# A change to a kernel

A Trainium2 kernel in raw Bass. Each change is traced through the code before it is run; then its result is given, and at the end why.

## The inputs

From the reference program:

~~~python
D_MODEL = 1024
BATCH = 1
SEQ = 256
DEPTH = 1
GRID_W = 64
CTX_LEN = 256
N_HEADS = 4
D_KEY = D_MODEL // 2
D_VAL = D_MODEL
HEAD_K = D_KEY // N_HEADS
HEAD_V = D_VAL // N_HEADS
DECAY_RANK = 16
DECAY_TAU = 16.0
CHUNK = 64
D_CONV = D_MODEL
CONV_W = 3
D_FF = ((-(-8 * D_MODEL // 3)) + 255) // 256 * 256
EPS = 1e-6
IN_SPLITS = (D_KEY, D_KEY, D_VAL, D_VAL, 2 * DECAY_RANK, D_CONV, D_CONV, D_CONV, D_MODEL, D_MODEL)
N_IN = sum(IN_SPLITS)
Q_BLOCK = 128
D_FF_2 = 2816
FFN_RES_WEIGHT = 0.5
ADA_SUBLAYERS = 3
ADA_WIDTH = ADA_SUBLAYERS * 3 * D_MODEL
MLA_HEADS = 8
MLA_Q_RANK = 256
MLA_KV_RANK = 128
MLA_NOPE = 64
MLA_ROPE = 32
MLA_V = 64
ROPE_THETA = 10000.0
CA_HEADS = 8
CA_HEAD_DIM = 64
CA_LEFT_CHUNKS = 8
CA_BAND = CA_LEFT_CHUNKS + 1
MAX_REL_DIST = 256
CA_WIDTH = CA_HEADS * CA_HEAD_DIM
MLA_OUT_WIDTH = MLA_HEADS * MLA_V
W_IN_COLS = MLA_Q_RANK + MLA_KV_RANK + MLA_ROPE + 3 * CA_WIDTH + 2 * D_MODEL
NEG_INF = -1e30
_drawn_inputs = setup_inputs
def setup_inputs(seed=0):
    out = dict(first_inputs(seed))
    for name, value in second_inputs(seed + 1).items():
        if name != "x":
            out[name + "_2"] = value
    return out
def setup_inputs(seed=0):
    import zlib
    import numpy as np
    out = dict(_drawn_inputs(seed))
    spreads = {}
    factors = {'ctx': 2.909,
     'c_ctx': 4.092,
     'b_ada': 4.261,
     'g_mix': 6.292,
     'w_dec_up': 3.168,
     'b_dec': 38.377,
     'g_head': 64.0,
     'g_ffn': 29.118,
     'g_final': 2.794,
     'mla_q_norm_2': 8.0,
     'mla_kv_norm_2': 3.252,
     'rel_bias_2': 4.617,
     'ffn2_norm_2': 3.999}
    for name, (base, spread) in spreads.items():
        noise = np.random.default_rng([zlib.crc32(name.encode()), seed]).standard_normal(out[name].shape)
        drawn = base * np.exp(spread * noise) if base else spread * noise
        out[name] = __import__('jax').numpy.asarray(drawn.astype(out[name].dtype))
    for name, factor in factors.items():
        out[name] = (out[name] * factor).astype(out[name].dtype)
    return out
~~~

## The kernel

This version passes the check below. Parts that the changes do not touch are left out, as marked.

~~~python
import math
from contextlib import ExitStack
import concourse.bass as bass
from concourse import mybir
F32 = mybir.dt.float32
F32R = mybir.dt.float32r
U32 = mybir.dt.uint32
I32 = mybir.dt.int32
ALU = mybir.AluOpType
ACT = mybir.ActivationFunctionType
AX = mybir.AxisListType
P = 128
# ... lines 13 to 15 left out
KD = D // P
# ... lines 17 to 22 left out
NF = DFF // 256
# ... lines 24 to 29 left out
UC = 256
# ... lines 31 to 42 left out
BASE_FFN = [N1, N1 + NFF, N1 + 2 * NFF + N2]
# ... lines 44 to 46 left out
U_K, U_V, U_Q, U_CB = (P1.index((s, 0)) for s in ("k", "v", "q", "cb"))
TOKEN_MAJOR = ("v", "g", "mix_out", "ql", "kl", "cv", "out2")
def unit_banks(base, plan):
    banks, held, before = [], {}, []
    for n, (kind, m) in enumerate(plan):
        if n == 0:
            b = [0, 7] if kind == "dd" else [0]
        elif kind in DUAL:
            b = [4, 7] if n % 2 == 0 else [5, 6]
        elif kind in ("uq", "ukv"):
            b = [0, 1, 2, 3]
        elif kind in ("bra", "brb"):
            b = [4, 5] if m % 2 == 0 else [6, 7]
        else:
            b = [4 + n % 2]
        before.append(sorted({held[x] for x in b if x in held}))
        for x in b:
            held[x] = n
        banks.append(b)
    return banks, before
BANKS1, BEFORE1 = unit_banks(0, P1)
BANKS2, BEFORE2 = unit_banks(0, P2)
DVE_EVACS = ("ch", "g", "gla_out", "mix_out", "bra", "brb", "out2")
def evac_counts(plan, start_act, start_dve):
    a, v, out = start_act, start_dve, []
    for kind, _ in plan:
        if kind in DVE_EVACS:
            v += 1
            out.append(("dve", v))
        else:
            a += 1
            out.append(("act", a))
    return out, a, v
EV1, A1, V1 = evac_counts(P1, 0, 0)
EV2, _, _ = evac_counts(P2, A1, V1)
JOBS = []
for _kind in ("mla", "ca"):
    JOBS += [(_kind, 0, (0, 2, 4, 6)), (_kind, 0, (1, 3, 5, 7))]
    JOBS += [(_kind, 1, hs) for hs in ((0, 2), (1, 3), (4, 6), (5, 7))]
NJ = len(JOBS)
ADA = []
for _blk, _col in ((0, 2), (0, 3), (0, 4), (0, 5),
                   (1, 0), (1, 1), (1, 2), (1, 3), (1, 4),
                   (1, 5), (1, 6), (1, 7),
                   (1, 8)):
    ADA += [(_blk, _col * D + 256 * n) for n in range(4)]
# ... lines 93 to 102 stand in the diff
GATE_UNITS = [0, 12, 24, 36, 48]
NORM_UNITS = {2: (4, 8), 3: (16, 20), 4: (28, 32), 5: (40, 44)}
VEC = {"g_mix": 0, "g_ffn": 8, "ffn1_norm_2": 16, "mix_norm_2": 24, "ffn2_norm_2": 32,
       "b_dec": 40, "w_conv": 48, "mla_q_norm_2": 72, "mla_kv_norm_2": 74}
NVEC = 75
PARTIAL = {2: 0, 5: 2}
BROWS = 48 + 72
ADA2_STEP = [1, 3, 5, 7]
def build(nc, a, out):
    with ExitStack() as ctx:
        def sb(name, shape, dt=F32):
            return ctx.enter_context(nc.sbuf_tensor(name, shape, dt))
        def sem(name):
            return ctx.enter_context(nc.semaphore(name))
        X = sb("X", [P, TT, D])
        raw = [sb(f"raw{i}", [P, KD * UC]) for i in range(RING)]
        whi = [sb(f"whi{i}", [P, KD * UC], F32R) for i in range(RING)]
        wlo = [sb(f"wlo{i}", [P, KD * UC], F32R) for i in range(RING)]
        ada_raw = sb("ada_raw", [P, KD, UC])
        A_both = sb("A_both", [P, KD, 2, T], F32R)
        A_hi, A_lo = A_both[:, :, 0, :], A_both[:, :, 1, :]
        B_hi = sb("B_hi", [P, KD, T], F32R)
        B_lo = sb("B_lo", [P, KD, T], F32R)
        KB = 256
        arena = sb("arena", [P, 87 * KB])
        ones = sb("ones", [P, P])
        twin = [ctx.enter_context(nc.psum_tensor(f"twin{i}", [P, 2, 512], F32)) for i in range(4)]
        bank = [twin[i // 2][:, i % 2, :] for i in range(8)]
        def at(kb, words):
            return arena[:, int(kb * KB):int(kb * KB) + words]
        def at3(kb, *shape):
            n = math.prod(shape)
            v = at(kb, n)
            if len(shape) == 2:
                return v.rearrange("p (a b) -> p a b", a=shape[0])
            if len(shape) == 3:
                return v.rearrange("p (a b c) -> p a b c", a=shape[0], b=shape[1])
            return v
        ident = at(85, P)
        small = int(85.5 * KB)
        used = [0]
# ... lines 144 to 162 left out
        cos, sin = trig.rearrange("p (s t r) -> p s t r", s=2, t=TT)[:, 0], \
            trig.rearrange("p (s t r) -> p s t r", s=2, t=TT)[:, 1]
        alpha = trig.rearrange("p (g h c) -> p g h c", g=8, h=2)
        acc = at(0, 20 * UC)
        GR = at(20, D)
        ada0 = [at3(8 * j, KD, UC) for j in range(8)]
        ctxX = at3(64, TT, D)
        craw = at3(81, 3, KD)
        vrows = at(82, P)
        brows = at(82.5, P)
        arow = ada_raw[0:2, :, :].rearrange("p a b -> p (a b)")
        ddT = arena[0:2 * RANK, 20 * KB:22 * KB].rearrange("p (s t) -> p s t", s=2)
        v_l = at3(24, TT, D)
        on = v_l
        v_c = at3(32, TT, D)
        sigb = at3(32, KD, T)
        qT1 = at3(40, H1, T)
        kT1 = at3(44, H1, T)
        siga = at3(40, KD, T)
        kTc = at3(48, H1, T)
        Eb = [at(52 + 2 * g, 512) for g in range(4)]
        Lb = [at(60 + 2 * g, 512) for g in range(4)]
        Qb = [at(12 + 2 * g, 512) for g in range(4)]
        k_tokc = [at3(52 + 2 * g, TT, 2, P) for g in range(4)]
        k_tok = [at3(kb, TT, 2, P) for kb in (48, 50, 44, 46)]
        scT = [at3(68 + 2 * x, TT, 2, P) for x in range(2)]
        later_S = [[at(kb, 512) for kb in kbs] for kbs in ((32, 34, 36), (38, 8, 10))]
        Mc, Ml = [at(81, 512), at(68, 512)], [at(83, 512), at(70, 512)]
        Xr = at3(52, TT, D)
        msk64 = at(72, 512)
        ones256 = at(74, 256)
        causal = [at(75, P), at(75.5, P)]
        ghb = at(76, HV)
        wdec = arena[0:2 * RANK, 77 * KB:81 * KB].rearrange("p (d n) -> p d n", d=2)
        T0, T1 = at(81, 512), at(83, 512)
        yT = X[:, :, :].rearrange("p t d -> p (t d)").rearrange("p (k t) -> p k t", k=KD)
        Xf = X[:, :, :].rearrange("p t d -> p (t d)")
        cbS = [Xf[:, 0:512], at(77, 512)]
        ccS = [Xf[:, 512:1024], at(79, 512)]
        uS, yS = Xf[:, 1024:1536], Xf[:, 1536:2048]
        finrow = [at(52, D), at(56, D)]
# ... lines 204 to 209 stand in the diff
        aF, bF = at(60, 512), at(62, 512)
        xg = at3(44, TT, D)
        qf = at3(24, TT, H2, QH)
        kf = at3(30, TT, H2, QH)
        vm = at3(36, TT, H2 * VD)
        qlS = at3(40, TT, QR)
        klS = at3(42, TT, KVR + ROPE)
        latF = at3(32, 3, T)
        Pb = [at(40, 512), at(42, 512)]
        qT2 = at3(44, H2, T)
        kT2 = at3(52, H2, T)
        caq = at3(60, 4, T)
        cak = at3(64, 4, T)
        cav = at3(68, TT, 512)
        U = at(72, 2048)
        st2 = int(80 * KB)
        mx = arena[:, st2:st2 + 8].rearrange("p (a b) -> p a b", a=2)
        sm = arena[:, st2 + 8:st2 + 40].rearrange("p (a b) -> p a b", a=4)
        rin = arena[:, st2 + 40:st2 + 72].rearrange("p (a b) -> p a b", a=4)
        ss2 = arena[:, st2 + 72:st2 + 76]
        rs2 = arena[:, st2 + 76:st2 + 80]
        inv = arena[:, st2 + 80:st2 + 96]
        ang = arena[:, st2 + 96:st2 + 128]
        nrd = arena[:, st2 + 128:st2 + 160]
        posi = arena[:, st2 + 160:st2 + 162]
        posf = arena[:, st2 + 162:st2 + 164]
        siga2 = at3(24, KD, T)
        sigb2 = at3(44, KD, T)
        osb = at3(32, TT, 512)
        osb2 = at3(40, TT, 512)
        pT = [T0, T1]
        rot = [arena[:, (81 * KB) + 256 * n:(81 * KB) + 256 * n + 256].rearrange("p (t h r) -> p t h r", t=TT, h=H2)
               for n in range(4)]
        landed = [sem(f"landed{i}") for i in range(RING)]
        hi_ready = sem("hi_ready")
        lo_ready = sem("lo_ready")
        unit_used = sem("unit_used")
        act_evac = sem("act_evac")
        dve_evac = sem("dve_evac")
        act_chain = sem("act_chain")
        dve_chain = sem("dve_chain")
        pool_chain = sem("pool_chain")
        ada_landed = sem("ada_landed")
        ada_landed_p = sem("ada_landed_p")
        ada_mac = sem("ada_mac")
        ada_sum = sem("ada_sum")
        start_ada = [sem(f"start_ada{j}") for j in range(8)]
        c_in = sem("c_in")
        c_silu = sem("c_silu")
        vec_in = sem("vec_in")
        x_in = [sem("x_in0"), sem("x_in1")]
        dec_in = sem("dec_in")
        xr_in = sem("xr_in")
        u_in = sem("u_in")
        pos_in = sem("pos_in")
        gr_in = sem("gr_in")
        ident_done = sem("ident_done")
        ada0_mm = sem("ada0_mm")
        ada0_row = sem("ada0_row")
        consts = sem("consts")
        vec_tr = sem("vec_tr")
        vec_done = sem("vec_done")
        as_mm = sem("as_mm")
        as_done = sem("as_done")
        gr_mm = sem("gr_mm")
        gr_done = sem("gr_done")
        x_ready = sem("x_ready")
        sq_done = sem("sq_done")
        rstd_done = sem("rstd_done")
        xn_done = sem("xn_done")
        tr_done = sem("tr_done")
        h_done = sem("h_done")
        h_dve = sem("h_dve")
        hhi_done = sem("hhi_done")
        hlo_done = sem("hlo_done")
        zd_mm = sem("zd_mm")
        z_abs = sem("z_abs")
        z_log = sem("z_log")
        z_min = sem("z_min")
        scan_done = sem("scan_done")
        d_done = sem("d_done")
        ex_done = sem("ex_done")
        eq_done = sem("eq_done")
        ek_done = sem("ek_done")
        ktc_tr = sem("ktc_tr")
        ktc_sb = sem("ktc_sb")
        kt_tr = sem("kt_tr")
# ... lines 297 to 324 left out
        prod_done = sem("prod_done")
# ... lines 326 to 336 left out
        second_sum = sem("second_sum")
        fhi_done = sem("fhi_done")
        flo_done = sem("flo_done")
        lat_rs = sem("lat_rs")
        lat_n = sem("lat_n")
        lat_tr = sem("lat_tr")
        lat_f = sem("lat_f")
        lat_hi = sem("lat_hi")
        lat_lo = sem("lat_lo")
        ang_done = sem("ang_done")
        trig_done = sem("trig_done")
        rope_done = sem("rope_done")
        qk_tr = sem("qk_tr")
        qk_sb = sem("qk_sb")
        js_mm = sem("js_mm")
        js_sb = sem("js_sb")
        jp_done = sem("jp_done")
        jt_mm = sem("jt_mm")
        jt_sb = sem("jt_sb")
        jo_mm = sem("jo_mm")
        osb_done = sem("osb_done")
        jx_done = sem("jx_done")
        ot_tr = sem("ot_tr")
        ohi_done = sem("ohi_done")
        olo_done = sem("olo_done")
        x_part = sem("x_part")
        frs_done = sem("frs_done")
        fin_in = sem("fin_in")
        inv_done = sem("inv_done")
        out_done = sem("out_done")
        gh_in = sem("gh_in")
        stored = sem("stored")
        evac_sem = {"act": act_evac, "dve": dve_evac}
        def ring(u):
            return u % RING
        def landings(u, i=0):
            return lin(16, i, 16 * (u // RING + 1))
        def ada_order(n):
            return (ADA_DVE if n in ADA_DVE else ADA_POOL).index(n)
        def ada_done(n):
            if n in ADA_DVE:
# ... lines 378 to 386 stand in the diff
            return a * i + b
        def feed_forward_steps(eng, f, step):
            end = NF - 1 if f < 2 else NF - 4
            with eng.Fori(0, (end - 1) // 3) as j:
                for m in range(1, 4):
                    step((j, m), m)
            for i in range(end, NF - 1):
                step(i, i)
        def cview(w, c0, n=UC):
            return w.rearrange("(k p) n -> p k n", p=P)[:, :, c0:c0 + n]
        def unit_source(kind, n):
            w1, w2 = a["w_in"][0], a["w_in_2"][0]
            first = {"dd": (w1, DD0), "k": (w1, K0), "v": (w1, V0), "q": (w1, Q0), "g": (w1, G0), "cb": (w1, CB0),
                     "cc": (w1, CC0), "ch": (w1, CHH0), "ga": (w1, GA0), "gb": (w1, GB0),
                     "conv_out": (a["w_conv_out"][0], 0), "gla_out": (a["w_gla_out"][0], 0),
                     "mix_out": (a["w_mix_out"][0], 0), "ql": (w2, QL0), "kl": (w2, KL0), "cq": (w2, CQ0),
                     "ck": (w2, CK0), "cv": (w2, CV0), "ga2": (w2, SA0), "gb2": (w2, SB0),
                     "out2": (a["w_out_2"][0], 0)}
            if kind in first:
                w, c0 = first[kind]
                return cview(w, c0 + UC * n), KD, UC
            if kind == "uq":
                return cview(a["mla_w_uq_2"][0], 0, 768), 2, 768
            if kind == "ukv":
                return cview(a["mla_w_ukv_2"][0], 0, 1024), 1, 1024
            w = a["w_branch_a_2"][0] if kind == "bra" else a["w_branch_b_2"][0]
            return cview(w, 512 * n, 512), 4, 512
        ffn_w = [(a["w_ffn_in"][0], a["w_ffn_out"][0]), (a["ffn1_w_in_2"][0], a["ffn1_w_out_2"][0]),
                 (a["ffn2_w_in_2"][0], a["ffn2_w_out_2"][0])]
        def ada_source(n):
            blk, c0 = ADA[n]
            w = a["w_ada"][0] if blk == 0 else a["w_ada_2"][0]
            return w.rearrange("(p k) n -> p k n", k=KD)[:, :, c0:c0 + UC]
        tok = "o (t p) d -> p (o t) d"
        block = ctx.enter_context(nc.Block())
        @block.sync
        def _(sp):
            def load_unit(u, kind, n):
                src, k, w = unit_source(kind, n)
                if u >= RING:
                    sp.wait_ge(lo_ready, u - RING + 1)
                dst = raw[ring(u)][:, 0:k * w].rearrange("p (k w) -> p k w", k=k)
                sp.dma_start(dst, src).then_inc(landed[ring(u)], 16)
            def load_ada(n):
                sp.wait_ge(*ada_done(n - 1))
                sp.dma_start(ada_raw[:], ada_source(n)).then_inc(ada_landed, 16)
            def load_ffn(f):
                w_in, w_out = ffn_w[f]
                u0 = BASE_FFN[f]
                w_in = w_in.rearrange("(k p) n -> p k n", p=P)
                w_out = w_out.rearrange("(k p) n -> p k n", p=P)
                def load(u, i, src, k):
                    sp.wait_ge(lo_ready, lin(3, i, u - RING + 1))
                    sp.dma_start(raw[ring(u)][:].rearrange("p (k w) -> p k w", k=k), src)\
                        .then_inc(landed[ring(u)], 16)
                def piece(a, i, b, n):
                    if isinstance(i, tuple):
                        return bass.ds(lin(a, i, b), n)
                    return slice(a * i + b, a * i + b + n)
                def step(i, m):
                    load(u0 + 2, i, w_in[:, :, piece(UC, i, UC, UC)], KD)
                    load(u0 + 3, i, w_in[:, :, piece(UC, i, DFF + UC, UC)], KD)
                    load(u0 + 4, i, w_out[:, piece(2, i, 0, 2), :], 2)
                    if f < 2:
                        n0 = NADA1 + NADAF * f
# ... lines 452 to 458 stand in the diff
                    elif m in LAST_STEPS and i == m:
                        load_ada(ADA_LAST + LAST_STEPS.index(m))
                load(u0, 0, w_in[:, :, 0:UC], KD)
                load(u0 + 1, 0, w_in[:, :, DFF:DFF + UC], KD)
                step(0, 0)
                feed_forward_steps(sp, f, step)
                load(u0 + 3 * NF - 1, 0, w_out[:, 2 * (NF - 1):2 * NF, :], 2)
            for s, name in enumerate(("c", "c_ctx", "c_2")):
                src = a[name] if name == "c_ctx" else a[name].rearrange("o n -> (o n)")
                sp.dma_start(craw[:, s, :], src.rearrange("(p k) -> p k", k=KD)).then_inc(c_in, 16)
            for j in range(8):
                if j == 2:
                    for name, r0 in VEC.items():
                        v = a[name]
                        n = math.prod(v.shape) // P
                        src = bass.AP(tensor=v.tensor, offset=0, ap=[[P, n], [1, P]])
                        sp.dma_start(vrows[r0:r0 + n, :], src).then_inc(vec_in, 16)
                    for name, r0, n in (("b_ada", 0, 48), ("b_ada_2", 48, 72)):
                        src = bass.AP(tensor=a[name].tensor, offset=0, ap=[[P, n], [1, P]])
                        sp.dma_start(brows[r0:r0 + n, :], src).then_inc(vec_in, 16)
                sp.dma_start(ada0[j], a["w_ada"][0].rearrange("(p k) n -> p k n", k=KD)[:, :, UC * j:UC * j + UC])\
                    .then_inc(start_ada[j], 16)
                if j == 3:
                    sp.dma_start(ctxX, a["ctx"].rearrange(tok, p=P)).then_inc(x_in[0], 16)
                    sp.dma_start(X[:], a["x"].rearrange(tok, p=P)).then_inc(x_in[1], 16)
            for u, (kind, n) in enumerate(P1):
                load_unit(u, kind, n)
                if (kind, n) == ("gla_out", 0):
                    sp.wait_ge(on_done, 8)
                    sp.dma_start(Xr, a["x"].rearrange(tok, p=P)).then_inc(xr_in, 16)
            load_ffn(0)
            sp.wait_ge(x_ready, 2)
            for q, name in enumerate(("g_final", "final_norm_2")):
                if q == 0:
                    sp.dma_start(finrow[q], a[name].partition_broadcast(P)).then_inc(fin_in, 16)
            rb = a["rel_bias_2"]
            sp.dma_start(U, bass.AP(tensor=rb.tensor, offset=129 * H2, ap=[[H2, P], [1, T * H2]])).then_inc(u_in, 16)
# ... lines 496 to 503 stand in the diff
            yv = out.rearrange(tok, p=P)
            for t in range(TT):
                sp.wait_ge(out_done, t + 1)
                sp.dma_start(yv[:, t, 0:512], XN[:, t, 0:512]).then_inc(stored, 16)
                sp.wait_ge(out_act, t + 1)
                sp.dma_start(yv[:, t, 512:D], XN[:, t, 512:D]).then_inc(stored, 16)
            sp.wait_ge(stored, 64)
        def hidden_part(v, m):
            return v[:, 2 * (m % 3):2 * (m % 3) + 2, :].rearrange("p a b -> p (a b)")
        def norm_source(n):
            return ctxX if n == 0 else X[:] if n == 1 else XN
        def norm_dest(n):
            return (B_hi, B_lo) if n == 0 else (A_hi, A_lo)
        def norm_bank(n, b):
            return {0: (4, 5, 6, 0), 1: (1, 2, 3, 4), 2: (5, 6, 7, 2), 5: (4, 6, 7, 2)}.get(n, (4, 5, 6, 2))[b]
        def column_bank(n):
            return 7 if n in (3, 4) else 3
        def gate_bank(r):
            return {0: 6, 3: 2}.get(r, 4)
        def h_count(n, k):
            return 4 + 4 * (n - 2) + 2 * (k // 4) + k % 2 + 1
        def norm_count(n, k):
            return 8 + 8 * (n - 2) + k + 1
        def low_count(n):
            return 8 * n
        def norm_fp32(n):
            return HF1[n] if n < 2 else HF
        def head_group(n2, half):
            return {6: half, 7: 2 + half, 8: 4 + half, 9: 6 + half}.get(n2)
        def score_bank(j):
            return 3 if j % 2 and j < NJ - 2 else 6
        def job_slot(n2, half):
            return 2 * (n2 - 10) + half if 10 <= n2 < 18 else None
        def gla_pass(g):
            d, p = divmod(g, 2)
            return d, p, [c if d == 0 else NC - 1 - c for c in range(NC)]
        def middle_and_last(d):
            return (CH // 2 - 1, CH - 1) if d == 0 else (CH // 2, 0)
        def state(g, n):
            return Eb[g] if n == 0 else later_S[g % 2][n - 1]
# ... lines 544 to 550 left out
        def _(pool):
# ... lines 552 to 559 left out
            def gate_bias(r):
                blk, c0 = ADA[GATE_UNITS[r]]
                b = a["b_ada"] if blk == 0 else a["b_ada_2"]
                pool.dma_start(GR, b[0, c0:c0 + D].partition_broadcast(P)).then_inc(gr_in, 16)
            def negative_root(dst, src):
                return nc.gpsimd.tensor_tensor(dst, src, mhalf[:, 0:dst.shape[1]], ALU.pow)
            def norm(n):
                for t in range(TT):
                    c = 2 * n + t
                    pool.wait_ge(sq_done, c + 1)
                    root(rstd[:, c:c + 1], ss[:, c:c + 1], D).then_inc(rstd_done, 1)
            def split_norm(n):
                pool.wait_ge(part_done, 1 if n == 2 else 2)
                p0 = PARTIAL[n]
                part = ss[:, p0:p0 + TT]
                link(nc.gpsimd.tensor_scalar(part, part, EPS, None, ALU.add))
                for t in range(TT):
                    c = 2 * n + t
                    pool.wait_ge(sq_done, (4 if n == 2 else 6) + t + 1)
                    part = ss[:, p0 + t:p0 + t + 1]
                    link(nc.gpsimd.tensor_tensor(part, part, ss[:, c:c + 1], ALU.add))
                    negative_root(rstd[:, c:c + 1], part).then_inc(rstd_done, 1)
            def piece_norm(f, c0, done):
                for t in range(TT):
                    p = [part8[:, 2 * t + x:2 * t + x + 1] for x in range(2)]
                    pool.wait_ge(sq_piece, 4 * f + 2 * t + 1)
                    link(nc.gpsimd.tensor_scalar(p[0], p[0], EPS, None, ALU.add))
                    pool.wait_ge(sq_piece, 4 * f + 2 * t + 2)
                    link(nc.gpsimd.tensor_tensor(p[0], p[0], p[1], ALU.add))
                    negative_root(rstd[:, c0 + t:c0 + t + 1], p[0]).then_inc(done, 1)
            def twice_norm():
                for t in range(TT):
                    p = [part8[:, 2 * t + x:2 * t + x + 1] for x in range(2)]
                    g = [part8[:, 4 + 2 * t + x:4 + 2 * t + x + 1] for x in range(2)]
                    pool.wait_ge(sq_piece, 2 * t + 1)
                    link(nc.gpsimd.tensor_scalar(p[0], p[0], EPS, None, ALU.add))
                    pool.wait_ge(sqg_piece, 2 * t + 1)
                    pool.wait_ge(sq_piece, 2 * t + 2)
                    link(nc.gpsimd.tensor_tensor(p[0], p[0], p[1], ALU.add))
                    link(nc.gpsimd.tensor_scalar(p[1], p[0], EPS, None, ALU.mult))
                    link(nc.gpsimd.tensor_tensor(p[1], p[1], g[0], ALU.add))
                    pool.wait_ge(sqg_piece, 2 * t + 2)
                    link(nc.gpsimd.tensor_tensor(p[1], p[1], g[1], ALU.add))
                    negative_root(rstd[:, 6 + t:7 + t], p[1]).then_inc(rstd_done, 1)
# ... lines 604 to 619 stand in the diff
                link(ins)
                for k in range(0, KD // 2, 2):
                    ins = nc.gpsimd.tensor_tensor(v[:, k:k + 2, :], v[:, k:k + 2, :], v[:, k + 4:k + 6, :], ALU.add)
                link(ins)
                link(nc.gpsimd.tensor_tensor(v[:, 0:2, :], v[:, 0:2, :], v[:, 2:4, :], ALU.add))
                nc.gpsimd.tensor_tensor(dst, v[:, 0, :], v[:, 1, :], ALU.add).then_inc(ada_sum, 1)
            nc.gpsimd.memset(mhalf, -0.5)
            link(nc.gpsimd.memset(ident, 0.0))
            nc.gpsimd.affine_select(out=ident, in_=ident, compare_op=ALU.not_equal, fill=1.0, base=0,
                                    pattern=[[-1, P]], channel_multiplier=1).then_inc(ident_done, 1)
            norm(0)
            norm(1)
            nc.gpsimd.memset(one, 1.0)
            nc.gpsimd.memset(ones[:], 1.0)
            nc.gpsimd.memset(ones256, 1.0)
            nc.gpsimd.memset(causal[0], 1.0)
            nc.gpsimd.memset(causal[1], 1.0)
            nc.gpsimd.memset(wdec, 0.0)
            link(nc.gpsimd.memset(msk64, 1.0))
            for d, sgn in ((0, 1), (1, -1)):
                link(nc.gpsimd.affine_select(out=causal[d], in_=causal[d], compare_op=ALU.is_ge, fill=0.0, base=0,
                                             pattern=[[sgn, P]], channel_multiplier=-sgn))
            link(nc.gpsimd.affine_select(out=causal[0][:, CH:P], in_=causal[0][:, CH:P], compare_op=ALU.is_ge,
                                         fill=0.0, base=-CH, pattern=[[0, CH]], channel_multiplier=1))
            link(nc.gpsimd.affine_select(out=causal[1][:, 0:CH], in_=causal[1][:, 0:CH], compare_op=ALU.is_ge,
                                         fill=0.0, base=CH - 1, pattern=[[0, CH]], channel_multiplier=-1))
            nc.gpsimd.memset(msk64.rearrange("p (c j) -> p c j", j=CH)[:, :, 0:1], 0.0).then_inc(consts, 1)
# ... lines 647 to 669 stand in the diff
                ins = nc.gpsimd.memset(inv[:, f:f + 1], float(10000.0 ** (-2.0 * f / ROPE)))
# ... lines 671 to 685 stand in the diff
        @block.scalar
        def _(act):
            n_chain = [0]
            def link(ins):
                n_chain[0] += 1
                ins.then_inc(act_chain, 1)
                act.wait_ge(act_chain, n_chain[0])
            def run(o, i, f=ACT.Copy, **kw):
                return nc.scalar.activation(o, i, f, **kw)
            def split(u, i=0):
                if isinstance(i, int) and u + 3 * i >= UNITS:
                    return
                act.wait_ge(landed[ring(u)], landings(u, i))
                if not isinstance(i, int) or u + 3 * i >= RING:
                    act.wait_ge(unit_used, lin(3, i, u - RING + 1))
                run(whi[ring(u)][:], raw[ring(u)][:]).then_inc(hi_ready, 1)
            def squares(n):
                for t in range(TT):
                    c = 2 * n + t
                    if n < 2:
                        act.wait_ge(x_in[n], 16)
                        run(wlo[1 + n][:, D * t:D * t + D], (ctxX if n == 0 else X)[:, t, :], ACT.Square,
                            accum_out=ss[:, c:c + 1]).then_inc(sq_done, 1)
                        continue
                    act.wait_ge(x_ready, (0 if n == 2 else 4) + t + 1)
                    run(XN[:, t, D - UC:D], X[:, t, D - UC:D], ACT.Square, scale=float(D) ** -0.5,
                        accum_out=ss[:, c:c + 1]).then_inc(sq_done, 1)
            def partial_squares(n):
                act.wait_ge(x_part, 3 if n == 2 else 6)
                for t in range(TT):
                    ins = run(XN[:, t, 0:D - UC], X[:, t, 0:D - UC], ACT.Square, scale=float(D) ** -0.5,
                              accum_out=ss[:, PARTIAL[n] + t:PARTIAL[n] + t + 1])
                ins.then_inc(part_done, 1)
            def piece_squares(f):
                for t in range(TT):
                    for x in range(2):
                        j, cs = 2 * t + x, slice(512 * x, 512 * x + 512)
                        act.wait_ge(x_piece, 4 * f + j + 1)
                        run(XN[:, t, cs], X[:, t, cs], ACT.Square, scale=float(D) ** -0.5,
                            accum_out=part8[:, j:j + 1]).then_inc(sq_piece, 1)
                        if f == 0:
# ... lines 727 to 768 left out
            def evac1(u):
# ... lines 770 to 781 left out
                elif kind == "v":
                    run(v_l[:, :, UC * n:UC * n + UC], b3[0])
                    run(v_c[:, :, UC * n:UC * n + UC], b3[1]).then_inc(act_evac, 1)
# ... lines 785 to 805 left out
            def conv_tap(n):
                act.wait_ge(dve_evac, EV1[P1.index(("ch", n))][1])
# ... lines 808 to 841 left out
            def ctx_key_tokens(g):
                act.wait_ge(ktc_tr, g + 1)
# ... lines 844 to 889 left out
            def ffn(f):
                u0, n0 = BASE_FFN[f], NF * f
# ... lines 892 to 894 left out
                def silu(i, u, b):
                    cross_part(i, u, b, aF, first_copy)
                    act.wait_ge(first_sum, lin(1, i, n0 + 1))
                    run(sF, sF, ACT.Silu).then_inc(silu_done, 1)
                    cross_part(i, u + 1, b + 2, bF, second_copy)
                def high(i, m):
                    act.wait_ge(prod_done, lin(1, i, n0 + 1))
# ... lines 902 to 915 left out
            def second():
# ... lines 917 to 920 left out
                def evac2(n2):
# ... lines 922 to 937 left out
                    if kind == "cv":
                        run(cav[:, :, UC * n:UC * n + UC], b3).then_inc(act_evac, 1)
# ... lines 940 to 960 left out
                for n2 in range(N2):
# ... lines 962 to 1003 left out
                    if P2[n2] in (("bra", 0), ("bra", 1)):
                        v = (siga2, sigb2)[P2[n2][1]]
                        act.wait_ge(act_evac, EV2[n2 - 1][1] if n2 == P2.index(("bra", 0)) else EV2[n2 - 2][1])
# ... lines 1007 to 1068 left out
        def _(pe):
# ... lines 1070 to 1092 left out
            def first_product(u, o, x, halves, token_major, low, before, w0=None):
                each = 1 if low is hlo_done and before >= low_count(2) else 2
                for b in range(KD // each):
                    pe.wait_ge(low, before + (2 * b + 2 if low is hlo_done and each == 2 else b + 1))
# ... lines 1097 to 1128 left out
            def gate(r):
                g0 = GATE_UNITS[r]
                pe.wait_ge(*ada_done(g0 + 3))
                pe.wait_ge(gr_in, 16 * (r + 1))
                for x in range(2):
                    c = UC * ada_pos(g0) + 512 * x
                    ins = mm(bank[gate_bank(r) + x][:], ones[:], acc[:, c:c + 512], True, True)
                ins.then_inc(gr_mm, 1)
            def shift_and_scale(n, b):
                pe.wait_ge(*ada_done(NORM_UNITS[n][1] + 3))
                for x in range(2):
                    for k in range(KD):
                        c = UC * ada_pos(NORM_UNITS[n][x]) + P * k
                        ins = mm(bank[b][:, KD * x + k:KD * x + k + 1], acc[:, c:c + P], one, True, True)
                ins.then_inc(as_mm, 1)
# ... lines 1144 to 1218 left out
            def between_chunks(g):
# ... lines 1220 to 1222 left out
                for t in range(TT):
                    for h in range(2):
                        for c in (2 * t, 2 * t + 1):
                            S = state(g, order.index(c))
# ... lines 1227 to 1231 left out
            def gla(u, half):
# ... lines 1233 to 1238 left out
                if (u, half) == (U_V + 2, 0):
                    pe.wait_ge(ek_done, 4)
                    for g in range(4):
                        turn_keys(g, Eb[g], ktc_tr)
# ... lines 1243 to 1273 left out
            def ffn(f):
                u0, n0 = BASE_FFN[f], NF * f
# ... lines 1276 to 1293 left out
                def first_up(u, b, before):
                    for k in range(KD):
                        pe.wait_ge(hlo_done, before + k + 1)
# ... lines 1297 to 1299 left out
                def down(u, i, m, first, last):
                    pe.wait_ge(lo_ready, lin(3, i, u + 1))
                    pe.wait_ge(flo_done, lin(1, i, n0 + 1))
# ... lines 1303 to 1316 left out
                def step(i, m):
                    pe.wait_ge(prod_done, lin(1, i, n0 + 1))
# ... lines 1319 to 1326 left out
                pe.wait_ge(prod_done, n0 + 1)
                down(u0 + 4, 0, 0, True, False)
                feed_forward_steps(pe, f, step)
                pe.wait_ge(prod_done, n0 + NF)
                gate((1, 2, 4)[f])
                down(u0 + 2, NF - 1, NF - 1, False, True)
            def second():
# ... lines 1334 to 1380 left out
                for n2, (kind, n) in enumerate(P2):
# ... lines 1382 to 1418 left out
                    else:
                        first = {"ql": (hlo_done, low_count(4)), "out2": (mglo_done, 4)}
# ... lines 1421 to 1438 left out
            def after_half(n2, half, job, out_group):
# ... lines 1440 to 1451 left out
                if g is not None:
                    if g < 4:
                        pe.wait_ge(rope_done, 1)
                    else:
                        pe.wait_ge(rope_done, 2)
                        pe.wait_ge(act_evac, EV2[P2.index(("ukv", 0))][1])
# ... lines 1458 to 1469 left out
                if slot is not None:
                    if slot == 0:
                        pe.wait_ge(qk_sb, 8)
                        pe.wait_ge(act_evac, EV2[P2.index(("ukv", 0))][1])
# ... lines 1474 to 1477 left out
            for j in range(8):
# ... lines 1479 to 1487 left out
                for k in range(KD):
                    ins = mm(bank[j // 2][0:2, UC * (j % 2):UC * (j % 2) + UC], c3[:, k, 0:2], ada0[j][:, k, :],
# ... lines 1490 to 1496 left out
            ins.then_inc(as_mm, 1)
            norm(1)
            for u, (kind, n) in enumerate(P1):
# ... lines 1500 to 1505 left out
                if kind == "dd":
                    for x, low in ((1, 0), (0, 8)):
                        ins = first_product(u, bank[b[x]], (A, B)[x], 1, False, hlo_done, low, 0)
# ... lines 1509 to 1544 left out
        def _(dve):
# ... lines 1546 to 1565 left out
            def adapt(n, i, dst, blk):
                s = 0 if blk == 0 else 2
                arrived, count = ada_landing(n)
                dve.wait_ge(arrived, lin(16, i, count))
                for k in range(KD):
                    if k:
                        dve.wait_ge(ada_mac, lin(KD, i, KD * ada_order(n) + k))
                        ins = stt(dst, ada_raw[:, k, :], c3[:, k, s:s + 1], dst, ALU.mult, ALU.add)
                    else:
                        ins = ts(dst, ada_raw[:, k, :], c3[:, k, s:s + 1], None, ALU.mult)
                    ins.then_inc(ada_mac, 1)
            def columns(n, b, gain, bias0, src):
                dve.wait_ge(as_mm, max(1, n))
# ... lines 1579 to 1603 left out
            def low(n, b):
# ... lines 1605 to 1607 left out
                rest(lo[:, k, :], h[:, k, :], hi[:, k, :]).then_inc(hlo_done, 2)
            def norm_low(n):
# ... lines 1610 to 1613 left out
                def low(k):
# ... lines 1615 to 1617 left out
                    rest(lo[:, k, :], h[:, k, :], hi[:, k, :]).then_inc(hlo_done, 1)
# ... lines 1619 to 1691 left out
            def residual(u, n, b, count, old):
                T = (T0, T1)[n % 2].rearrange("p (t d) -> p t d", t=TT)
                cs = slice(UC * n, UC * n + UC)
# ... lines 1695 to 1697 left out
                g = GR[:, cs].unsqueeze(1).to_broadcast([P, TT, UC])
# ... lines 1699 to 1703 left out
            def last_residual(u, b, old):
                n = 3
                T3 = T1.rearrange("p (t d) -> p t d", t=TT)
                cs = slice(UC * n, UC * n + UC)
                dve.wait_ge(x_part, 2 if old is Xr else 5)
                for t in range(TT):
# ... lines 1710 to 1713 left out
                    ins = tt(T3[:, t, :], bank[1 if t else b][:, 0:UC], GR[:, cs], ALU.mult)
# ... lines 1715 to 1843 left out
            def ffn(f):
                u0, n0 = BASE_FFN[f], NF * f
                def product(i, b):
                    dve.wait_ge(first_copy, lin(1, i, n0 + 1))
                    if i != 0 or n0:
                        dve.wait_ge(prod_done, lin(1, i, n0))
                    tt(pair3(sF), pair3(aF), twin[b // 2][:, :, 0:T], ALU.add).then_inc(first_sum, 1)
                    dve.wait_ge(second_copy, lin(1, i, n0 + 1))
                    if i != 0 or n0:
                        dve.wait_ge(flo_done, lin(1, i, n0))
                    tt(pair3(hF), pair3(bF), twin[b // 2 + 1][:, :, 0:T], ALU.add).then_inc(second_sum, 1)
                    dve.wait_ge(second_sum, lin(1, i, n0 + 1))
                    dve.wait_ge(silu_done, lin(1, i, n0 + 1))
                    tt(hF, sF, hF, ALU.mult).then_inc(prod_done, 1)
                def low(i, m):
                    dve.wait_ge(fhi_done, lin(1, i, n0 + 1))
                    rest(hidden_part(B_lo, m), hF, hidden_part(B_hi, m)).then_inc(flo_done, 1)
                def step(i, m):
# ... lines 1862 to 1865 left out
                    if f < 2:
                        n1 = NADA1 + NADAF * f
                        if isinstance(i, int):
                            dst = acc[:, UC * (NADAF * f + i):UC * (NADAF * f + i) + UC]
                        else:
                            dst = acc[:, bass.ds(lin(UC, i, UC * NADAF * f), UC)]
                        adapt(n1, i, dst, ADA[n1 + m][0])
                    elif m in LAST_STEPS and i == m:
                        n1 = ADA_LAST + LAST_STEPS.index(m)
                        adapt(n1, 0, acc[:, UC * ada_pos(n1):UC * ada_pos(n1) + UC], ADA[n1][0])
# ... lines 1876 to 1910 left out
            def bias_col(n):
                blk, c0 = ADA[NORM_UNITS[n][0]]
                return (0 if blk == 0 else 48) + c0 // P
            def second():
# ... lines 1915 to 2019 left out
                for n2 in range(N2):
# ... lines 2021 to 2051 left out
                    if n2 in ADA2_STEP:
                        n = ADA_P2 + ADA2_STEP.index(n2)
                        adapt(n, 0, acc[:, UC * ada_pos(n):UC * ada_pos(n) + UC], ADA[n][0])
# ... lines 2055 to 2136 left out
~~~

## The check

Each version is built for the chip and then run in the instruction-level simulator with its race detector on. The run must end, and the outputs must be finite and agree with the reference within bounds. A version can fail by a data race, a semaphore race, a deadlock, NaN or inf, wrong values, a read of memory that it has not written, or a refusal by the build. The simulator fills memory that was never written with NaN and refuses most reads of bytes that still belong to an earlier tile.

## Change 1, to the kernel above

~~~diff
--- before.py
+++ after.py
@@ -93,10 +93,9 @@
 NADA1, NADAF, NADA2 = 16, 10, 12
 ADA_P2 = NADA1 + 2 * NADAF
 ADA_LAST = ADA_P2 + NADA2
-ADA_FFN = [n for n in range(len(ADA)) if NADA1 <= n < ADA_P2 or n >= ADA_LAST]
-ADA_MIX = [n for n in range(len(ADA)) if n not in ADA_FFN]
-ADA_DVE = [n for n in range(len(ADA)) if n in ADA_FFN or ADA_P2 <= n < ADA_P2 + 4]
+ADA_DVE = [n for n in range(len(ADA)) if NADA1 <= n < ADA_P2 + 4 or n >= ADA_LAST]
 ADA_POOL = [n for n in range(len(ADA)) if n not in ADA_DVE]
+ADA_BLOCK1 = 12
 LAST_STEPS = (0, NF - 4, NF - 3, NF - 2)
 def ada_pos(n):
     return n if n < NADA1 else n - NADA1 if n < ADA_P2 else n - ADA_P2
@@ -204,6 +203,8 @@
         XN = at3(24, TT, D)
         HF = at3(32, KD, T)
         HF1 = [at3(0, KD, T), at3(8, KD, T)]
+        ada_ffn = at3(64, KD, UC)
+        ada_mix = at3(12, KD, UC)
         sF = at(40, 512)
         hF = at(42, 512)
         yF = [at(44 + 2 * n, 512) for n in range(4)]
@@ -378,9 +379,15 @@
                 return ada_mac, KD * (ada_order(n) + 1)
             return ada_sum, ada_order(n) + 1
         def ada_landing(n):
-            if n in ADA_FFN:
-                return ada_landed, 16 * (ADA_FFN.index(n) + 1)
-            return ada_landed_p, 16 * (ADA_MIX.index(n) + 1)
+            if n in ADA_DVE:
+                return ada_landed, 16 * (ADA_DVE.index(n) + 1)
+            return ada_landed_p, 16 * (ADA_POOL.index(n) + 1)
+        def pool_rows(n):
+            if n < ADA_BLOCK1:
+                return ada_raw[:]
+            if n < NADA1:
+                return ada_ffn
+            return ada_mix if n <= ADA_P2 + 5 or n % 2 else ada_raw[:]
         def lin(a, i, b):
             if isinstance(i, tuple):
                 return i[0] * (3 * a) + (a * i[1] + b)
@@ -452,7 +459,7 @@
                         blk, c0 = ADA[n0 + m]
                         w = (a["w_ada"] if blk == 0 else a["w_ada_2"])[0].rearrange("(p k) n -> p k n", k=KD)
                         if n0 == NADA1 and m == 0:
-                            sp.wait_ge(*ada_done(n0 - 1))
+                            sp.wait_ge(*ada_done(ADA_BLOCK1 - 1))
                         else:
                             sp.wait_ge(ada_mac, lin(KD, i, KD * ada_order(n0)))
                         sp.dma_start(ada_raw[:], w[:, :, piece(UC, i, c0 - UC * m, UC)]).then_inc(ada_landed, 16)
@@ -496,8 +503,11 @@
             sp.dma_start(posi.bitcast(I32), a["positions_2"].rearrange("o (t p) -> p (o t)", p=P),
                          allow_slow_non_contiguous=True).then_inc(pos_in, 16)
             load_ffn(1)
+            load_ada(ADA_P2)
             for n2, (kind, n) in enumerate(P2):
                 load_unit(BASE_P2 + n2, kind, n)
+                if n2 - 6 in ADA2_STEP[:3]:
+                    load_ada(ADA_P2 + 1 + ADA2_STEP.index(n2 - 6))
             load_ffn(2)
             sp.wait_ge(x_ready, 6)
             sp.dma_start(finrow[1], a["final_norm_2"].partition_broadcast(P)).then_inc(fin_in, 16)
@@ -604,16 +614,12 @@
                 for t in range(TT):
                     negative_root(rstd[:, 12 + t:13 + t], part8[:, 2 * t:2 * t + 1]).then_inc(frs_done, 1)
             def load_ada(n):
-                if n:
-                    pool.wait_ge(*ada_done(n - 1))
-                else:
-                    pool.wait_ge(as_mm, 1)
-                pool.dma_start(ada_raw[:], ada_source(n)).then_inc(ada_landed_p, 16)
+                pool.dma_start(pool_rows(n), ada_source(n)).then_inc(ada_landed_p, 16)
             def adapt(n):
                 s = 0 if ADA[n][0] == 0 else 2
                 dst = acc[:, UC * ada_pos(n):UC * ada_pos(n) + UC]
                 pool.wait_ge(*ada_landing(n))
-                v = ada_raw
+                v = pool_rows(n)
                 for k in range(0, KD, 2):
                     ins = nc.gpsimd.tensor_tensor(v[:, k:k + 2, :], v[:, k:k + 2, :],
                                                   c3[:, k:k + 2, s:s + 1].to_broadcast([P, 2, UC]), ALU.mult)
@@ -647,23 +653,32 @@
             pool.dma_start(ghb, a["g_head"][0].partition_broadcast(P)).then_inc(gh_in, 16)
             for d in range(2):
                 pool.dma_start(wdec[RANK * d:RANK * d + RANK, d, :], a["w_dec_up"][0, d]).then_inc(dec_in, 16)
+            pool.wait_ge(as_mm, 1)
             load_ada(0)
-            pool.wait_ge(hlo_done, 16)
+            pool.wait_ge(ktc_tr, 4)
             for n in range(8):
                 adapt(n)
+                pool.wait_ge(*ada_done(n))
                 load_ada(n + 1)
             for t in range(TT):
                 pool.wait_ge(osq_done, t + 1)
                 root(orstd[:, 4 * t:4 * t + 4], oss[:, 4 * t:4 * t + 4], HV).then_inc(orstd_done, 1)
-            for n in range(8, NADA1):
+            for n in range(8, ADA_BLOCK1):
                 adapt(n)
-                if n + 1 < NADA1:
+                if n + 1 < ADA_BLOCK1:
+                    pool.wait_ge(*ada_done(n))
                     load_ada(n + 1)
                 if n == 8:
                     pool.wait_ge(on_done, 8)
                     gate_bias(0)
             split_norm(2)
             gate_bias(1)
+            for n in range(ADA_BLOCK1, NADA1):
+                if n > ADA_BLOCK1:
+                    pool.wait_ge(*ada_done(n - 1))
+                load_ada(n)
+                pool.wait_ge(prod_done, 2 * (n - ADA_BLOCK1) + 1)
+                adapt(n)
             twice_norm()
             gate_bias(2)
             for f in range(HR):
@@ -671,15 +686,22 @@
             ins.then_inc(inv_done, 1)
             piece_norm(1, 8, rstd_done)
             gate_bias(3)
-            load_ada(ADA_P2)
+            pool.wait_ge(as_mm, 4)
+            load_ada(ADA_P2 + 4)
             for j, w in ((0, QR), (1, KVR)):
                 pool.wait_ge(act_evac, EV2[j][1])
                 root(rs2[:, 2 * j:2 * j + 2], ss2[:, 2 * j:2 * j + 2], w).then_inc(lat_rs, 1)
-            for n in range(ADA_P2, ADA_LAST):
-                if n > ADA_P2:
-                    load_ada(n)
-                if n in ADA_POOL:
-                    adapt(n)
+            adapt(ADA_P2 + 4)
+            pool.wait_ge(*ada_done(ADA_P2 + 4))
+            load_ada(ADA_P2 + 5)
+            adapt(ADA_P2 + 5)
+            pool.wait_ge(*ada_done(ADA_P2 + 3))
+            load_ada(ADA_P2 + 6)
+            for n in range(ADA_P2 + 6, ADA_LAST):
+                if n + 1 < ADA_LAST:
+                    pool.wait_ge(*ada_done(n - 1))
+                    load_ada(n + 1)
+                adapt(n)
             split_norm(5)
             gate_bias(4)
             piece_norm(2, 14, frs_done)
~~~

### Trace

1. Hunks in order.
- Unit lists: `ADA_FFN`/`ADA_MIX` go, `ADA_DVE` is rewritten, and `ADA_BLOCK1 = 12` is new.
- Views: `ada_ffn` at arena kb 64..72 and `ada_mix` at kb 12..20.
- `ada_landing` now splits by engine (`ADA_DVE`/`ADA_POOL`); `pool_rows` picks the buffer.
- SP, FFN 0: first wait becomes `ada_done(11)`.
- SP, second plan: `load_ada(36)`, then 37, 38, 39 after units 7, 9, 11.
- Pool `load_ada` loses its own waits and uses `pool_rows`; `adapt` does likewise.
- Pool start: waits on `as_mm` 1 and `ktc_tr` 4, with units 12..15 moved after `gate_bias(1)` behind `prod_done`.
- Pool second plan: `as_mm` 4, units 40..47 with a prefetch, semaphore `ada_landed_p`.

2. Numbering. `ADA` has 13*4 = 52 units; `ADA_P2` = 36 and `ADA_LAST` = 48. The old `ADA_DVE` was 16..35, 48..51 and 36..39; the new one is 16..39 and 48..51, the same set. So `ada_order` and `ada_mac` counts do not move. `ADA_POOL` is 0..15 and 40..47, where 40 has index 16, 42 index 18 and 43 index 19.

3. DVE landings. Unit 16 waits 16, unit 26 waits 176, unit 36 waits 336. SP issues 20 loads in FFNs 0 and 1, then 36, so the 21st landing is unit 36. Unit 48 has index 24 and count 400, after 36..39. Each SP load waits for the previous adaptation (`sp.wait_ge(*ada_done(n - 1))`), so one load at a time is outstanding on `ada_landed`.

4. Is `ada_raw` free when SP loads unit 16? Pool units 0..11 use it, and `ada_done(ADA_BLOCK1 - 1)` is `ada_sum` 12, after unit 11's last read. Units 12..15 use `ada_ffn`. No overlap.

5. Is kb 64..72 free in FFN 0? `aF` and `bF` end at 64, `finrow` and `Xr` end at 60, and `U` starts at 72. Earlier holders `ctxX`, `Lb`, `scT` and `Ml` belong to the mixer. Pool's load of 12 follows `split_norm(2)`, which waits `sq_done` 5 and 6, squares made after `x_ready`. Later, `cak` is written in the second plan, after PE's `gate(1)` has waited `ada_done(15)`. The printed views leave the region free.

6. Are units 12..15 early enough? Norm 2 needs `ada_done(11)` only. Gate 1, at the end of FFN 0, needs `ada_done(15)`. Pool waits `prod_done` 1, 3, 5, 7, all reachable with 11 products from `DFF // 256`. FFN 0 on DVE writes acc positions 0..9, while Pool writes 12..15. Neither a cycle nor an overlap is visible.

7. Does `ktc_tr` 4 replace `hlo_done` 16 safely? `HF1` covers kb 0..16, which Pool's first acc rows overwrite. PE's dd unit waits `hlo_done` up to 8 and then up to 16 before it reaches unit `U_V + 2`, where `turn_keys` runs for four groups. PE therefore carries the old condition. Pool has already issued `consts`, the `wdec` loads and both early norms, so PE needs nothing held behind this wait. First trip: adapt(0), wait `ada_sum` 1, load 1. At n = 7, load 8 follows `ada_sum` 8. Only one load is outstanding here.

8. `ada_mix` at kb 12..20 covers acc positions 12..19. Those hold units 28..35, read by norm 4's `shift_and_scale`. The first `as_mm` increment is the starting one, and norms 2, 3, 4 add 2, 3, 4. `pool.wait_ge(as_mm, 4)` precedes the load of 40, so that read is finished. Pool destinations 40..47 are positions 4..11, kb 4..12, clear of the buffer. DVE writes position 12 for unit 48 in FFN 2; norm 5's PE products wait `ada_done(47)`, and DVE `columns` waits `as_mm` 5. Closed at both ends.

9. Can SP's late loads of 37..39 deadlock DVE? `landings` grows by 16 per three units, so the ring is three. The load of 37 follows unit 7, which needs `lo_ready` for unit 4, while DVE wants 37 at n2 = 3. This needs DVE to be at least one low split ahead before its adapt; 38 (unit 9, low of 6, used at 5) and 39 (unit 11, low of 8, used at 7) ask the same. The lines that order the splits in that loop are left out, so this stays undecided.

10. Pool's second-plan buffers by hand. Load 40 to mix, adapt 40, wait 40, load 41 to mix, adapt 41. Wait `ada_done(39)`, load 42 to `ada_raw`, which DVE has finished reading. In the loop at n = 42: wait `ada_done(41)`, load 43 to mix, adapt 42. At n = 43: wait `ada_done(42)`, load 44 to `ada_raw`, adapt 43. At n = 46: wait 45, load 47, adapt 46; then adapt 47. Every buffer is released before it is refilled, so the bytes alternate properly.

11. Do the landing counts still identify a load? Load 42 is followed by `pool.wait_ge(*ada_done(n - 1))` with n - 1 = 41, and nothing there waits for 42's landing. Load 43 is then issued with `.then_inc(ada_landed_p, 16)` on the same semaphore. Units 0..15, 40 and 41 have contributed 16*18 = 288. `adapt(42)` waits `ada_landed_p` >= 304 while both 42 and 43 may be in flight.

12. Could queue order save that wait? The Trainium skill's page "DMA: Bandwidth & Descriptors" says that a transfer's engines finish independently, each adding one, and that with two transfers in flight on one semaphore the count can be filled by the later one's early completions. It also gives no completion order from a shared queue. So, say, 10 increments from 42 and 6 from 43 make 304 while part of `ada_raw` is stale. The following multiply reads it.

13. The overlap repeats: at n = 43 unit 43 can still be in flight when 44 is issued, and so on up to 46 with 47. The earlier Pool loops avoid it by `ada_done(n)` before the next load, and `start_ada` gives each concurrent load its own semaphore. The fault is confined to the new prefetch loop.

14. Weighing. Buffers, acc ranges and the moved waits close; step 9 is an open but less likely hang. The wait at 304, which increments of two different unordered DMAs can meet, is structural: nothing printed orders 42's landing before 43's issue. The forecast is that the race detector reports a semaphore race on `ada_landed_p` at unit 42, ahead of any wrong value.

Verdict before the run: it fails with a semaphore race (chance of passing: 12 in 100).

### Result

The version failed with a semaphore race.

~~~text
SemaphoreRace: Pool (I-1018) waits for semaphore $112 ada_landed_p >= 304, which can be met by Pool (I-1014) (incremented it to 304) and also by Pool (I-1016) (incremented it to 320): on hardware the wait may pass after either.
~~~

## Trying a fix

Step 11 already found it: Pool I-1018 is the wait of `adapt(42)` for `ada_landed_p` >= 304; I-1014 and I-1016 are the loads of 42 and 43, both in flight. Keeping the prefetch needs separate semaphores for neighbours. Step 13's later pairs need the same repair.

~~~diff
--- before.py
+++ after.py
@@ -253,4 +253,5 @@
         ada_landed = sem("ada_landed")
         ada_landed_p = sem("ada_landed_p")
+        ada_landed_q = sem("ada_landed_q")
         ada_mac = sem("ada_mac")
         ada_sum = sem("ada_sum")
@@ -382,5 +383,9 @@
             if n in ADA_DVE:
                 return ada_landed, 16 * (ADA_DVE.index(n) + 1)
-            return ada_landed_p, 16 * (ADA_POOL.index(n) + 1)
+            odd = [m for m in ADA_POOL if m > ADA_P2 + 6 and m % 2]
+            if n in odd:
+                return ada_landed_q, 16 * (odd.index(n) + 1)
+            even = [m for m in ADA_POOL if m not in odd]
+            return ada_landed_p, 16 * (even.index(n) + 1)
         def pool_rows(n):
             if n < ADA_BLOCK1:
@@ -615,5 +620,5 @@
                     negative_root(rstd[:, 12 + t:13 + t], part8[:, 2 * t:2 * t + 1]).then_inc(frs_done, 1)
             def load_ada(n):
-                pool.dma_start(pool_rows(n), ada_source(n)).then_inc(ada_landed_p, 16)
+                pool.dma_start(pool_rows(n), ada_source(n)).then_inc(ada_landing(n)[0], 16)
             def adapt(n):
                 s = 0 if ADA[n][0] == 0 else 2
~~~

Units 43, 45 and 47 count 16, 32 and 48 on `ada_landed_q`; 42, 44 and 46 count 304, 320 and 336 on `ada_landed_p`. A load of the same parity is issued only after the earlier unit's `ada_done`, hence after its landing wait, so no semaphore has two loads in flight. One more semaphore is used. The remaining risk is a fault hidden behind this one, in the left-out lines or in the open order of step 9. Chance of passing: 84 in 100.

The patched version passed the check.

The run confirms that `ada_landed_q` clears the race and that nothing behind it fails the check; the patched version was not run on a chip. The patch cures the fault: 42 and 43, and each later pair, now count on different semaphores, with no added wait. It keeps the prefetch and gives up only one more semaphore. The try is wrong that keeping the prefetch needs separate semaphores. Waiting for unit n's landing before `load_ada(n + 1)` would also mend it, since the later increments would then be ordered after the counted ones. The load of n + 1 could still run beside the arithmetic of unit n; only the two loads would no longer be in flight together.

## Why change 1 failed

The deciding rule comes from the Trainium skill's page "DMA: Bandwidth & Descriptors": with two transfers in flight on one semaphore, the later one's early engine increments can fill the count. Before the change, `load_ada` held `pool.wait_ge(*ada_done(n - 1))`, so the previous unit was consumed before the next load was issued.

On a chip the multiply could read parts of `ada_raw` that have not landed. The skill page reports such stale reads on trn2; this kernel was not run there.

The trace in hindsight. The forecast of the trace was right, and steps 11 and 12 decided it. Step 3 is wrong that every SP load waits for the previous adaptation through the line it quotes: unit 16's load waits for unit 11, and the later loads of FFNs 0 and 1 wait on `ada_mac`. Its conclusion, one load at a time on `ada_landed`, still holds.

Step 13's later pairs follow from the same loop; the message names only the first. Step 9 rested on left-out split lines and stayed open. The patched version keeps those SP loads of 37 to 39, so its pass settles that doubt for the simulator. Steps 5 and 7 also leaned partly on unseen code, for the older holders of kb 64 to 72 and for PE's unit order; the patched version keeps both.

To carry over. When a DMA may be issued before an earlier one on the same semaphore is waited for, check each wait for at least a count: every increment that it does not count must be ordered after the wait or after the increments that it counts. Where neither holds, use another semaphore or add a wait, since separate buffers and correct cumulative counts do not tell the landings apart.
